# Opening section: transposes and first projections on unnormalised rows of the first two row tiles, with the RMS scale applied afterwards, and a new order for the first weight splits

A Trainium2 kernel in Tile, reviewed for correctness before it was run.

## The reference

~~~python
import math
import jax, jax.numpy as jnp
from jax import lax
import numpy as np
D_MODEL = 1024
BATCH = 1
SEQ = 512
DEPTH = 1
D_CONV = 1024
CONV_K = 31
D_RNN = 1280
LRU_HEADS = 16
LRU_BLOCK = D_RNN // LRU_HEADS
LRU_CONV_K = 4
LRU_C = 8.0
D_FF = ((int(math.ceil(8 * D_MODEL / 3)) + 255) // 256) * 256
IN_SPLITS = (2 * D_CONV, D_RNN, D_RNN, D_MODEL, D_MODEL)
D_IN = sum(IN_SPLITS)
EPS = 1e-6
kernel_name = "hybrid_conformer_conv_rglru_gated_block"
def rmsnorm(x, g):
    xf = x.astype(jnp.float32)
    y = xf * lax.rsqrt(jnp.mean(xf * xf, axis=-1, keepdims=True) + EPS)
    return (y * g.astype(jnp.float32)).astype(x.dtype)
def layernorm(x, g, b):
    xf = x.astype(jnp.float32)
    mu = jnp.mean(xf, axis=-1, keepdims=True)
    xc = xf - mu
    var = jnp.mean(xc * xc, axis=-1, keepdims=True)
    y = xc * lax.rsqrt(var + EPS) * g.astype(jnp.float32) + b.astype(jnp.float32)
    return y.astype(x.dtype)
def causal_depthwise_conv(u, w, b):
    k, c = w.shape
    u_pad = jnp.pad(u, ((0, 0), (k - 1, 0), (0, 0)))
    y = lax.conv_general_dilated(
        u_pad, w[:, None, :].astype(u.dtype), window_strides=(1,), padding='VALID',
        dimension_numbers=('NWC', 'WIO', 'NWC'), feature_group_count=c)
    return y + b.astype(u.dtype)
def _linear_recurrence_combine(left, right):
    a1, b1 = left
    a2, b2 = right
    return a1 * a2, a2 * b1 + b2
def rg_lru(xb, wa, ba, wx, bx, lam):
    bsz, s, d = xb.shape
    xf = xb.astype(jnp.float32)
    xh = xf.reshape(bsz, s, LRU_HEADS, LRU_BLOCK)
    r = jax.nn.sigmoid(jnp.einsum('bshi,hij->bshj', xh, wa.astype(jnp.float32)).reshape(bsz, s, d)
                       + ba.astype(jnp.float32))
    i = jax.nn.sigmoid(jnp.einsum('bshi,hij->bshj', xh, wx.astype(jnp.float32)).reshape(bsz, s, d)
                       + bx.astype(jnp.float32))
    log_a = -LRU_C * r * jax.nn.softplus(-lam.astype(jnp.float32))
    a = jnp.exp(log_a)
    mult = jnp.sqrt(-jnp.expm1(2.0 * log_a))
    bterm = mult * (i * xf)
    _, h = lax.associative_scan(_linear_recurrence_combine, (a, bterm), axis=1)
    return h.astype(xb.dtype)
def setup_inputs(seed: int = 0) -> dict:
    key = jax.random.key(seed)
    ks = jax.random.split(key, 32)
    f32 = jnp.float32
    L = DEPTH
    def nrm(k, shape, fan_in, scale=1.0):
        return jax.random.normal(k, shape, f32) * (scale * fan_in ** -0.5)
    def small(k, shape, s=0.02):
        return jax.random.normal(k, shape, f32) * s
    x = jax.random.normal(ks[0], (BATCH, SEQ, D_MODEL), f32)
    a0 = jax.random.uniform(ks[16], (L, D_RNN), f32, 0.9, 0.999)
    lru_lambda = jnp.log(a0) - jnp.log1p(-a0)
    return {
        "x": x,
        "norm1_g": 1.0 + small(ks[1], (L, D_MODEL)),
        "w_in": nrm(ks[2], (L, D_MODEL, D_IN), D_MODEL),
        "b_in": small(ks[3], (L, D_IN)),
        "conv_dw_w": nrm(ks[4], (L, CONV_K, D_CONV), CONV_K),
        "conv_dw_b": small(ks[5], (L, D_CONV)),
        "conv_ln_g": 1.0 + small(ks[6], (L, D_CONV)),
        "conv_ln_b": small(ks[7], (L, D_CONV)),
        "conv_w_out": nrm(ks[8], (L, D_CONV, D_MODEL), D_CONV),
        "conv_b_out": small(ks[9], (L, D_MODEL)),
        "lru_conv_w": nrm(ks[10], (L, LRU_CONV_K, D_RNN), LRU_CONV_K),
        "lru_conv_b": small(ks[11], (L, D_RNN)),
        "lru_wa": nrm(ks[12], (L, LRU_HEADS, LRU_BLOCK, LRU_BLOCK), LRU_BLOCK),
        "lru_ba": small(ks[13], (L, D_RNN)),
        "lru_wx": nrm(ks[14], (L, LRU_HEADS, LRU_BLOCK, LRU_BLOCK), LRU_BLOCK),
        "lru_bx": small(ks[15], (L, D_RNN)),
        "lru_lambda": lru_lambda,
        "lru_w_out": nrm(ks[17], (L, D_RNN, D_MODEL), D_RNN),
        "w_mix_out": nrm(ks[18], (L, D_MODEL, D_MODEL), D_MODEL),
        "norm2_g": 1.0 + small(ks[19], (L, D_MODEL)),
        "ffn_w1": nrm(ks[20], (L, D_MODEL, D_FF), D_MODEL),
        "ffn_w3": nrm(ks[21], (L, D_MODEL, D_FF), D_MODEL),
        "ffn_w2": nrm(ks[22], (L, D_FF, D_MODEL), D_FF),
        "norm_f_g": 1.0 + small(ks[23], (D_MODEL,)),
    }
def reference(x, norm1_g, w_in, b_in, conv_dw_w, conv_dw_b, conv_ln_g, conv_ln_b,
              conv_w_out, conv_b_out, lru_conv_w, lru_conv_b, lru_wa, lru_ba, lru_wx,
              lru_bx, lru_lambda, lru_w_out, w_mix_out, norm2_g, ffn_w1, ffn_w3, ffn_w2,
              norm_f_g):
    split_idx = list(np.cumsum(IN_SPLITS)[:-1])
    for l in range(DEPTH):
        h = rmsnorm(x, norm1_g[l])
        z = h @ w_in[l] + b_in[l]
        z_glu, z_rx, z_rg, z_ga, z_gb = jnp.split(z, split_idx, axis=-1)
        u = z_glu[..., :D_CONV] * jax.nn.sigmoid(z_glu[..., D_CONV:])
        u = causal_depthwise_conv(u, conv_dw_w[l], conv_dw_b[l])
        u = jax.nn.silu(layernorm(u, conv_ln_g[l], conv_ln_b[l]))
        y_a = u @ conv_w_out[l] + conv_b_out[l]
        xb = causal_depthwise_conv(z_rx, lru_conv_w[l], lru_conv_b[l])
        hb = rg_lru(xb, lru_wa[l], lru_ba[l], lru_wx[l], lru_bx[l], lru_lambda[l])
        y_b = (hb * jax.nn.gelu(z_rg, approximate=True)) @ lru_w_out[l]
        m = jax.nn.sigmoid(z_ga) * y_a + jax.nn.sigmoid(z_gb) * y_b
        x = x + m @ w_mix_out[l]
        h = rmsnorm(x, norm2_g[l])
        x = x + (jax.nn.silu(h @ ffn_w1[l]) * (h @ ffn_w3[l])) @ ffn_w2[l]
    return rmsnorm(x, norm_f_g)
_drawn_inputs = setup_inputs
def setup_inputs(seed=0):
    import zlib
    import numpy as np
    out = dict(_drawn_inputs(seed))
    spreads = {}
    factors = {'norm1_g': 5.179,
     'b_in': 2.971,
     'conv_dw_b': 16.362,
     'conv_ln_g': 40.078,
     'conv_ln_b': 42.212,
     'conv_b_out': 30.379,
     'lru_conv_b': 11.073,
     'lru_ba': 41.321,
     'lru_bx': 35.742,
     'norm2_g': 16.303,
     'norm_f_g': 24.489}
    for name, (base, spread) in spreads.items():
        noise = np.random.default_rng([zlib.crc32(name.encode()), seed]).standard_normal(out[name].shape)
        drawn = base * np.exp(spread * noise) if base else spread * noise
        out[name] = __import__('jax').numpy.asarray(drawn.astype(out[name].dtype))
    for name, factor in factors.items():
        out[name] = (out[name] * factor).astype(out[name].dtype)
    return out
~~~

## The kernel before

This version passed the check below.

Parts that the change does not touch are left out, as marked.

~~~python
from contextlib import ExitStack, nullcontext
import concourse.bass as bass
import concourse.tile as tile
from concourse import mybir
from concourse.masks import make_identity
from concourse._compat import with_exitstack
F32 = mybir.dt.float32
F32R = mybir.dt.float32r
AF = mybir.ActivationFunctionType
ALU = mybir.AluOpType
P = 128
T = 512
D = 1024
DC = 1024
DR = 1280
DF = 2816
KC = 31
KL = 4
EPS = 1e-6
LRU_C = 8.0
NH, HB = 16, 80
NT = T // P
ND = D // P
NR = DR // P
NF = DF // P
SLOTS, SHORT = 63, 5
RAW = 4
HL = 5
AHEAD = 4
BEHIND = 5
WARM = 13
PACK = HB // 2
ROWS_G = HB + PACK
MEAN_LAG, LAG = 9, 7
LANE_IN, LANE_OUT, XB_LAG, STEP_ROOM, LOAD_AHEAD, GATE_LAG = 3, 0, 1, 8.3, 2, 2
PIECES = 3
OUT_PIECES = {0: "1", 1: "111", 2: "01", 3: "11", 4: "111", 5: "101", 6: "111", 7: "111", 8: "101", 9: "101", 10: "100"}
SEVEN = (1, 2, 3, 4, 5, 6, 7, 8, 9, 10)
BEGUN, BEGUN_LATER = (1, 2), (3,)
SUMS_AT, SUMS_STEP, SUMS_LAG, STORE_LAG = 3, 3, 2, 2
STORED_LAG = 3
SUMS_DENSE, SUMS_OWN, SUMS_EACH = 22, 40, (56, 68)
F_LATE, F_AT, OUT_MIX, MIX_LATE_LAG, LATE_LAG = 2, 6, 1, 2, 8
OUT_IN = 0
KEPT = {2: 1, 3: 2, 4: 3, 5: 4, 6: 5, 7: 6, 8: 7, 9: 7, 10: 7}
ROWS = [
# ... lines 47 to 49 left out
    ("conv_dw_w", 248),
]
def head_rows(h):
    c0, c1, out = HB * h, HB * h + HB, []
    while c0 < c1:
        n = min(c1, P * (c0 // P + 1)) - c0
        out.append((c0 // P, c0 % P, c0 - HB * h, n))
        c0 += n
    return out
@with_exitstack
def tile_block(ctx, tc, a, out):
    nc = tc.nc
    pool = lambda name, bufs, **k: ctx.enter_context(tc.tile_pool(name=name, bufs=bufs, **k))
    consts = pool("consts", 1)
    raws = pool("raws", RAW)
    hls = pool("hls", HL)
    wsums = pool("wsums", PIECES)
    psum = pool("psum", 6, space=bass.MemoryType.PSUM)
    psum2 = pool("psum2", 2, space=bass.MemoryType.PSUM)
    def tiles(tag, bufs):
        p_ = pool(tag, bufs)
        return lambda name, dtype=F32: p_.tile([P, T], dtype, tag=tag, name=name)
    longt, shortt = tiles("long", SLOTS), tiles("short", SHORT)
    def pairt(name, dtype=F32R):
        return longt(f"{name}h", dtype), longt(f"{name}l", dtype)
    def bank(name):
        return psum.tile([P, T], F32, tag="mm", name=name)
    def bank2(name):
        return psum2.tile([P, T], F32, tag="cv", name=name)
    vec, act, pe, pool_e = nc.vector, nc.scalar, nc.tensor, nc.gpsimd
    newest = {}
    put_off = []
    def sub(eng, o, x, y):
        return eng.tensor_tensor(out=o, in0=x, in1=y, op=ALU.subtract)
    def split_to(h, l, full, eng, copy=act.copy):
        copy(h, full)
        if eng is None:
            put_off.append((l, full, h.bitcast(F32)))
            return h, l
        last = sub(eng, l, full, h.bitcast(F32))
        newest["sub" if eng is pool_e else "low"] = last.ins
        return h, l
    def first_parts(h, l, full):
        for cs in (slice(0, T), slice(T, 2 * T)):
            (pool_e if cs.start else vec).tensor_copy(h[:, cs], full[:, cs])
            newest["sub"] = sub(pool_e, l[:, cs], full[:, cs], h[:, cs].bitcast(F32)).ins
        return h, l
    def copy_halves(h, full):
        act.copy(h[:, :T], full[:, :T])
        act.copy(h[:, T:], full[:, T:])
    def lows_put_off(behind):
        while put_off:
            with tc.issue_after(behind):
                sub(vec, *put_off.pop(0))
    def split(name, full, eng, p_=None, copy=act.copy):
        p_ = p_ or pairt(name)
        return split_to(*p_, full, eng, copy)
    chunks = []
    held = {}
    emitted = [0]
    loaded_raw = {}
    def wchunk(key, src, kt, cols, where="hl", lo=pool_e, after=None):
        chunks.append((key, src, kt, cols, where, lo, after))
    def load_chunk(i):
        key, src, kt, cols = chunks[i][:4]
        raw = raws.tile([P, 1024], F32, tag="raw", name=f"raw_{key}")
        if i == 0:
            for k in range(0, kt, 4):
                nc.sync.dma_start(raw[:, k * cols : (k + 4) * cols].rearrange("p (k n) -> p k n", k=4), src[:, k : k + 4, :])
        elif callable(src):
            src(raw)
        else:
            newest["load"] = newest["any"] = nc.sync.dma_start(raw[:, : kt * cols].rearrange("p (k n) -> p k n", k=kt), src).ins
        loaded_raw[i] = raw
    def emit_chunk():
        key, src, kt, cols, where, lo, after = chunks[emitted[0]]
        if emitted[0] not in loaded_raw:
            load_chunk(emitted[0])
        raw = loaded_raw.pop(emitted[0])
        emitted[0] += 1
        n = kt * cols
        rv = raw[:, :n]
        if where == "gate":
            hl = hls.tile([P, 2, 1024], F32R, tag="hl", name=f"hl_{key}")
            h = hl[:, 0, :n]
            after(rv, h)
            held[key] = h
        elif where == "hl":
            hl = hls.tile([P, 2, 1024], F32R, tag="hl", name=f"hl_{key}")
            if emitted[0] == 1:
                h, l = first_parts(hl[:, 0, :n], hl[:, 1, :n], rv)
            else:
                h, l = split_to(hl[:, 0, :n], hl[:, 1, :n], rv, lo, act.copy if emitted[0] > 2 else copy_halves)
            held[key] = (h.rearrange("p (k n) -> p k n", k=kt), l.rearrange("p (k n) -> p k n", k=kt))
        else:
            held[key] = [
                split_to(longt(f"{key}h{i}", F32R), longt(f"{key}l{i}", F32R), rv[:, i * T : (i + 1) * T], lo)
                for i in range(2)
            ]
    def emit_to(n):
        while emitted[0] < min(len(chunks), n):
            emit_chunk()
    def weights(key, ahead=AHEAD):
        i = next(i for i, c in enumerate(chunks) if c[0] == key)
        emit_to(i + 1 + ahead)
        newest["at"] = i
        return held.pop(key)
    w_in = a["w_in"][0].rearrange("(k p) n -> p k n", p=P)
    def w_in_chunk(m):
        wchunk(f"in{m}", w_in[:, :, m * P : (m + 1) * P], ND, P, lo=vec if len(chunks) == 1 else pool_e)
    GLU, RX, RG, GA, GB = 0, 16, 26, 36, 44
    gate_view = lambda v: v.rearrange("p (g e m n) -> p g e m n", g=2, e=2, m=2)
    def gate_chunk(q):
        def load(raw):
            v = gate_view(raw[:, :640])
            for g, name in enumerate(("lru_wa", "lru_wx")):
                w = a[name][0, 2 * q : 2 * q + 2]
                nc.sync.dma_start(v[PACK:ROWS_G, g, :, 0, :], w.rearrange("h r c -> r h c"))
                nc.sync.dma_start(v[:PACK, g].rearrange("p e m n -> p (e m) n"), w.rearrange("h (m r) c -> r (h m) c", m=2))
        def below(rv, h):
            x, y_ = (gate_view(v)[:ROWS_G] for v in (rv, h))
            act.copy(y_[:, :, :, 0, :], x[:, :, :, 0, :])
            sub(pool_e, y_[:, :, :, 1, :], x[:, :, :, 0, :], y_[:, :, :, 0, :].bitcast(F32))
            newest["sub"] = pool_e.tensor_copy(y_[:PACK, :, :, 1, :], x[:PACK, :, :, 1, :]).ins
        wchunk(f"gate{q}", load, 1, 640, where="gate", after=below)
    ORDER = """u0 u1 rx0 rx1 gb0 rx2 u2 gb1 h0 rx3 h1 h2 u3 rx4 h3 u4 h4 gb2 h5 rx5 h6 rg0 rx6 h7 u5 rx7 h8 gb3 rg1 rg2 rx8 h9 h10 rg3 gb4 u6 h11 rx9 h12 u7 h13 gb5 rg4 rg5 rg6 ga0 gb6 h14 ga1 gb7 ga2 rg7 h15 ga3 rg8 ga4 ga5 rg9 ga6 ga7""".split()
    ORDER = [(t.rstrip("0123456789"), int(t.lstrip("abcdefghijklmnopqrstuvwxyz"))) for t in ORDER]
# ... lines 177 to 186 left out
    for j in range(8):
        for hf in range(2):
            wchunk(f"lo{j}_{hf}", lru_out[:, 5 * hf : 5 * hf + 5, j * P : (j + 1) * P], 5, P, lo=vec)
    conv_out = a["conv_w_out"][0].rearrange("(k p) n -> p k n", p=P)
    for j in [0, 4, 1, 5, 2, 6, 3, 7]:
        wchunk(f"co{j}", conv_out[:, :, j * P : (j + 1) * P], ND, P, lo=vec)
    dram = ctx.enter_context(tc.tile_pool(name="dram", bufs=1, space=bass.MemoryType.DRAM))
    IN_PLACE = ("t2", "t1", "t4", "t3")
    class Quartered:
        def __init__(self, name, w, kh, lo, parts=(), step=None, on_pool=(), put_off=()):
            self.name, self.w, self.kh = name, w, kh
            self.step = step or 1
            self.tile = lambda k, i: k + kh * i if self.step == 1 else 2 * k + i
            self.parts = {n: [None] * kh for n in parts}
            self.all_sums = [dram.tile([P, 4, T], F32, tag=f"{name}t_{k}", name=f"{name}t_{k}") for k in range(kh)]
            self.sums = {(n, k): self.all_sums[k][:, i, :] for i, n in enumerate(IN_PLACE) if n not in parts for k in range(kh)}
            self.at = {}
            def quarter(n, k):
# ... lines 205 to 207 left out
                return w[:, self.tile(k, i), h * T : (h + 1) * T]
            def chunk(key, of):
                def load(raw_t):
                    for i, q in enumerate(of):
                        nc.sync.dma_start(raw_t[:, i * T : (i + 1) * T], quarter(*q))
                for i, q in enumerate(of):
                    self.at[q] = (f"{name}{key}", i)
                wchunk(f"{name}{key}", load, len(of), T, lo=None if key in put_off else pool_e if key in on_pool else lo)
            for p_ in (("b11", "t1", "b21"), ("t2", "t3", "b22"), ("t4",)):
                p_ = [n for n in p_ if n not in parts]
# ... lines 218 to 222 left out
        def order(self):
            return [self.tile(k, i) for k in range(self.kh) for i in range(2)]
        def get(self, k, *names, ahead=AHEAD):
            out = []
            for n in names:
# ... lines 228 to 237 left out
        def make_sums(self, k):
            q = [raws.tile([P, 1024], F32, tag="raw", name=f"{self.name}ws{k}_{i}") for i in range(2)]
            for i, v in enumerate(q):
                nc.sync.dma_start(v, self.w[:, self.tile(k, i), :])
            (q11, q12), (q21, q22) = ((v[:, :T], v[:, T:]) for v in q)
            sub(vec, q22, q22, q12)
            sub(vec, q12, q12, q11)
            vec.tensor_tensor(out=q11, in0=q22, in1=q11, op=ALU.add)
            sub(vec, q21, q21, q11)
            if not self.parts:
                for i, v in enumerate(q):
                    nc.sync.dma_start(self.all_sums[k][:, 2 * i : 2 * i + 2, :], v.rearrange("p (m n) -> p m n", m=2))
                return
            for n, v in (("t1", q12), ("t2", q11), ("t3", q22), ("t4", q21)):
                if n in self.parts:
                    self.parts[n][k] = split(f"{self.name}{n}{k}", v, vec)
                else:
                    nc.sync.dma_start(self.sums[n, k], v)
    mixq = Quartered("mx", a["w_mix_out"][0].rearrange("(k p) n -> p k n", p=P), ND // 2, vec, ("t1", "t4"), put_off=("b22_2",))
    w1 = a["ffn_w1"][0].rearrange("(k p) n -> p k n", p=P)
    w3 = a["ffn_w3"][0].rearrange("(k p) n -> p k n", p=P)
    KF = NF // 2
    f_sums = {k: dram.tile([P, 2, 2, 1024], F32, tag=f"fs{k}", name=f"fs{k}") for k in SEVEN}
# ... lines 261 to 263 left out
    WHERE = {
        "b21": ("b2", 0, True), "b22": ("b2", 1, False), "t2": ("t0", 0, True),
        "t1": ("t0", 1, False), "t3": ("t1", 1, True), "t4": ("t1", 0, False),
    }
    def f_both(n, k, lo=vec):
        def load(raw_t):
            for i, w_ in enumerate((w1, w3)):
                if n[0] == "b":
                    src = f_quarter(n, k, w_, 0, 4)
# ... lines 273 to 276 left out
        wchunk(f"f{n}_{k}", load, 8, P, lo=lo)
    def f_chunks(k, some=("b2", "t0", "t1")):
        for n in some:
            for i, w_ in enumerate((w1, w3)):
                if n == "b2":
                    src = w_[:, 4:8, 2 * k * P : 2 * (k + 1) * P]
# ... lines 283 to 292 left out
    def piece_load(name, halves, queue=nc.sync):
        raw = wsums.tile([P, 1024], F32, tag="wsum", name=f"fws{name}")
# ... lines 295 to 298 left out
    def piece_sums(raw, dest, eng):
# ... lines 300 to 306 left out
        eng.tensor_tensor(out=q11, in0=q22, in1=q11, op=ALU.add)
        sub(eng, q21, q21, q11)
    def piece_store(raw, dest, queue=nc.sync):
        if len(dest.shape) == 4:
            dest = dest.rearrange("p m k n -> p (m k) n")
        return queue.dma_start(dest, raw.rearrange("p (m n) -> p m n", n=256))
    def make_f_sums():
# ... lines 314 to 316 left out
        while todo or sums_due or stores_due:
# ... lines 318 to 322 left out
            if todo and n >= next_at and len(sums_due) + len(stores_due) + (n < stored[0] + STORED_LAG) < PIECES:
# ... lines 324 to 327 left out
                def sums(raw=raw, dest=dest, own=n >= SUMS_OWN):
                    with tc.issue_after(newest["sub"]):
                        piece_sums(raw, dest, pool_e)
                        if own:
                            piece_store(raw, dest, pool_e)
                            return
                    def stores():
# ... lines 335 to 343 left out
    for k in BEGUN:
        for n in ("b11", "b21"):
            f_both(n, k, pool_e if (n, k) == ("b11", 2) else None if k == BEGUN[0] else vec)
    for k in BEGUN:
        f_both("t4", k, vec if k == BEGUN[0] else pool_e)
    for k in range(KF):
        if k in BEGUN + BEGUN_LATER:
# ... lines 351 to 356 left out
        else:
            for j in (2 * k, 2 * k + 1):
                wchunk(f"f1_{j}", w1[:, :, j * P : (j + 1) * P], ND, P, lo=vec if j else pool_e)
                wchunk(f"f3_{j}", w3[:, :, j * P : (j + 1) * P], ND, P, lo=vec)
            if k + 1 in SEVEN:
                for j in BEGUN_LATER:
# ... lines 363 to 365 left out
    x2_kept = [[dram.tile([P, T], F32, tag=f"x2k{t}{h}", name=f"x2k{t}{h}") for h in range(2)] for t in range(NT)]
    n_rows = sum(n for _, n in ROWS)
    n_first = ROWS[0][1]
    par = consts.tile([P, n_rows], F32, name="par")
    row_at = lambda c: (0, c) if c < n_first else (1 + (c - n_first) // P, (c - n_first) % P)
    at, col, parts = 0, {}, []
    for name, n in ROWS:
# ... lines 373 to 380 left out
        at += n
    rowt = [longt(f"rows{b}") for b in range(row_at(n_rows - 1)[0] + 1)]
    heads_b = longt("rowsh")
    pool_e.memset(heads_b[: 2 * NH, :P], 0.0)
    def load_head_rows():
        for g, name in enumerate(("lru_ba", "lru_bx")):
            nc.sync.dma_start(heads_b[g * NH : (g + 1) * NH, :HB], a[name][0].rearrange("(h p) -> h p", p=HB))
    def load_rows(i, queue=nc.sync):
# ... lines 389 to 392 left out
    wide = [wsums.tile([P, 1024], F32, tag="wsum", name=f"x{t}") for t in range(PIECES)]
    xt = [[w[:, :T], w[:, T:]] for w in wide] + [[longt(f"x{t}{h}") for h in range(2)] for t in range(PIECES, NT)]
    def load_x(t):
        if t < PIECES:
# ... lines 397 to 400 left out
    eps_t = consts.tile([P, 1], F32, name="eps_t")
    vec.memset(eps_t, EPS)
    warm = consts.tile([P, 1], F32, name="warm")
    act.activation(warm, eps_t, AF.Sqrt)
    first = [i for i, (lo, _, _) in enumerate(parts) if lo < n_first]
    for i in first:
        load_rows(i, nc.scalar)
    bh = consts.tile([HB, 2 * NH], F32, name="bh")
    ident = consts.tile([P, P], F32, name="ident")
    make_identity(nc, ident)
    ones = consts.tile([P, P], F32, name="ones")
    vec.memset(ones, 1.0)
    onesr = consts.tile([P, P], F32R, name="onesr")
    act.copy(onesr, ones)
    wp = bank2("warm")
    for _ in range(WARM):
        pe.matmul(wp[:, :P], ones, ones, start=True, stop=True)
    load_x(0)
    load_x(1)
    def rows_turned(c0, c1):
        pt = bank2(f"par_ps{c0}")
        for c in range(c0, c1, P):
            m = min(P, c1 - c)
            pe.transpose(pt[:, c - c0 : c - c0 + m], rowt[row_at(c)[0]][:m, :P], ident[:m, :m])
        at = T - 2 * NH
        if c0:
            pe.transpose(pt[:, at:], heads_b[: 2 * NH, :P], ident[: 2 * NH, : 2 * NH])
        (vec.tensor_copy if c0 else act.copy)(par[:, c0:c1], pt[:, : c1 - c0])
        if c0:
            act.activation(bh, pt[:HB, at:], AF.Copy, scale=0.5)
    def pc(name, i):
        return par[:, col[name] + i : col[name] + i + 1]
    def mm3(ps, ws, xs, lo_last=False):
# ... lines 434 to 438 left out
        for l, r in (q for qs in three for q in qs):
            pe.matmul(ps, l, r, start=i == 0, stop=i == n - 1)
            i += 1
    def w_tiles(key, kt, ahead=AHEAD):
        h, l = weights(key, ahead)
        return [(h[:, k, :], l[:, k, :]) for k in range(kt)]
    stats = consts.tile([P, 3 * NT, 3], F32, name="stats")
    n_stats = [0]
    def rstd_mean(ss):
        vec.tensor_scalar(out=ss[:, 0:1], in0=ss[:, 0:1], scalar1=1.0 / D, scalar2=EPS, op0=ALU.mult, op1=ALU.add)
    def rstd_begin(half, junk, mean=True):
        i = n_stats[0]
        n_stats[0] += 1
        ss, r = stats[:, i, :2], stats[:, i, 2:3]
        act.activation(junk, half, AF.Square, accum_out=ss[:, 0:1])
        if mean:
            rstd_mean(ss)
        return ss, r
    def rstd_end(begun, half, junk, invert=True):
        ss, r = begun
        act.activation(junk, half, AF.Square, accum_out=ss[:, 1:2])
        newest["root"] = act.activation(r, ss[:, 1:2], AF.Sqrt, scale=1.0 / D, bias=ss[:, 0:1]).ins
        if invert:
            vec.reciprocal(r, r)
        return r
    def rstd_of(halves, junk, between=None):
        begun = rstd_begin(halves[0], junk[0])
        if between:
            between()
        return rstd_end(begun, halves[1], junk[1])
    def turn_half(name, rows, gname, dest, hf, bk, some):
        cs = slice(hf * 256, hf * 256 + 256)
        for c in some:
            ps = bk[c % len(bk)](f"{name}{hf}{c}")
            for t in range(2):
                src = rows[2 * hf + t][c // 4][:, (c % 4) * P : (c % 4 + 1) * P]
                pe.transpose(ps[:, t * P : (t + 1) * P], src, ident)
            g = pc(gname, c)
            h, l = (v[:, cs] for v in dest[c])
            last_h = act.activation(h, ps[:, :256], AF.Copy, scale=g)
            last = vec.scalar_tensor_tensor(out=l, in0=ps[:, :256], scalar=g, in1=h.bitcast(F32), op0=ALU.mult, op1=ALU.subtract)
        return last_h.ins, last.ins
    def spot(c, ps):
        return ((c % 4, c // 4 * 256), ((0, 1, 2, 0, 3, 4, 5, 3)[c], c in (3, 7) and 256))[len(ps) == 6]
    def turn_rows(t, ps, half=None):
        some = (range(ND), (0, 3, 1, 2, 4, 7, 5, 6))[len(ps) == 6]
        for c in some if half is None else some[4 * half : 4 * half + 4]:
            b, at = spot(c, ps)
            at += P * (t % 2)
            pe.transpose(ps[b][:, at : at + P], xt[t][c // 4][:, (c % 4) * P : (c % 4 + 1) * P], ident)
    def turned_parts(hf, ps, some=range(ND)):
        cs = slice(hf * 256, hf * 256 + 256)
        for c in some:
            g = pc("norm1_g", c)
            b, at = spot(c, ps)
            p_ = ps[b][:, at : at + 256]
            h, l = (v[:, cs] for v in h1p[c])
            act.activation(h, p_, AF.Copy, scale=g)
            vec.scalar_tensor_tensor(out=l, in0=p_, scalar=g, in1=h.bitcast(F32), op0=ALU.mult, op1=ALU.subtract)
    def parts_of(pair_tiles, cs=slice(0, T)):
        return [(h[:, cs], l[:, cs]) for h, l in pair_tiles]
    h1p = [pairt(f"h1{c}") for c in range(ND)]
    def half_sum(t):
        i = n_stats[0]
        n_stats[0] += 1
        ss, r = stats[:, i, :2], stats[:, i, 2:3]
        vec.tensor_tensor_reduce(out=shortt(f"n1j{t}1"), in0=xt[t][1], in1=xt[t][1], scale=1.0 / D, scalar=EPS, op0=ALU.mult, op1=ALU.add, accum_out=ss[:, 1:2])
        return ss, r
    def root(t, begun):
        ss, r = begun
        act.activation(shortt(f"n1j{t}0"), xt[t][0], AF.Square, accum_out=ss[:, 0:1])
        act.activation(r, ss[:, 0:1], AF.Sqrt, scale=1.0 / D, bias=ss[:, 1:2])
        return r
    def first_sums(t):
        return root(t, half_sum(t))
    def scale_half(t, h, r, on_act=False):
        if on_act:
            act.activation(xt[t][h], xt[t][h], AF.Copy, scale=r)
        else:
            vec.tensor_scalar(out=xt[t][h], in0=xt[t][h], scalar1=r, scalar2=None, op0=ALU.mult)
    HALVES = [slice(0, 256), slice(256, 512)]
    EARLY = 2
    EARLY_IN = [(GLU + j + 8 * o) for j in range(EARLY) for o in range(2)]
    early = []
    def early_first(between):
        m = EARLY_IN[0]
        early.append((m, w_tiles(f"in{m}", ND, 0), bank(f"z{m}")))
        _, ws, ps = early[0]
        order = [(0, 0), (0, 1), (1, 0), (0, 2), (1, 1), (0, 3), (1, 2), (2, 0), (2, 1), (2, 2), (0, 4), (2, 3), (1, 3), (0, 5)]
        order += [(1, 4), (0, 6), (1, 5), (2, 4), (0, 7), (2, 5), (2, 6), (1, 6), (2, 7), (1, 7)]
        xs = parts_of(h1p, HALVES[0])
        for n, (m, c) in enumerate(order):
            (wh, wl), (xh, xl) = ws[c], xs[c]
            l, r = ((wh, xh), (wh, xl), (wl, xh))[m]
            pe.matmul(ps[:, HALVES[0]], l, r, start=n == 0, stop=n == len(order) - 1)
            if n == 0:
                between()
    def early_mm(i, hf):
        m = EARLY_IN[i]
        if hf == 0:
            early.append((m, w_tiles(f"in{m}", ND, 0), bank(f"z{m}")))
        _, ws, ps = early[i]
        mm3(ps[:, HALVES[hf]], ws, parts_of(h1p, HALVES[hf]), lo_last=hf == 0)
    def early_whole(i):
        m = EARLY_IN[i]
        early.append((m, w_tiles(f"in{m}", ND, 0), bank(f"z{m}")))
        mm3(early[i][2], early[i][1], parts_of(h1p), lo_last=True)
    ET = mybir.EngineType
    with tc.manual_schedule(engines={ET.PE, ET.Activation, ET.DVE, ET.SP, ET.Pool}):
        turned = [(bank if q < 5 else bank2)(f"tx0{q}") for q in range(6)]
        r0 = first_sums(0)
        vec.reciprocal(r0, r0)
        r1 = first_sums(1)
        scale_half(0, 0, r0)
        turn_rows(0, turned, 0)
        scale_half(0, 1, r0, True)
        rows_turned(0, n_first)
        vec.reciprocal(r1, r1)
        scale_half(1, 0, r1)
        turn_rows(1, turned, 0)
        emit_to(1)
        scale_half(1, 1, r1)
        turn_rows(0, turned, 1)
        load_chunk(1)
        load_x(2)
        load_x(3)
        load_chunk(2)
        load_chunk(3)
        turned_parts(0, turned, range(4))
        early_first(lambda: (turn_rows(1, turned, 1), turned_parts(0, turned, range(4, ND))))
        r2 = half_sum(2)
        emit_to(2)
        root(2, r2)
        early_mm(1, 0)
        vec.reciprocal(r2[1], r2[1])
        junk = [shortt(f"n1j3{h}") for h in range(2)]
        r3 = rstd_begin(xt[3][0], junk[0])
        for h in range(2):
            scale_half(2, h, r2[1])
        turned = [(bank2, bank)[q // 2](f"tx1{q}") for q in range(4)]
        turn_rows(2, turned)
        r3 = rstd_end(r3, xt[3][1], junk[1])
        for h in range(2):
            scale_half(3, h, r3)
        emit_to(3)
        load_head_rows()
        for i in range(len(parts)):
            if i not in first:
                load_rows(i)
        turn_rows(3, turned)
        emit_to(4)
        turned_parts(1, turned)
        early_mm(2, 0)
        early_mm(0, 1)
        rows_turned(n_first, n_rows)
        for m, n in ((GLU, 16), (GB, 8)):
            cols = par[:, col["b_in"] + m : col["b_in"] + m + n]
            act.activation(cols, cols, AF.Copy, scale=0.5)
        for i in (1, 2):
            early_mm(i, 1)
        early_whole(3)
    h1 = parts_of(h1p)
    sm = consts.tile([P, 4, NR], F32, name="sm")
    c4, c8 = (consts.tile([P, NR], F32, name=n) for n in ("c4", "c8"))
    def decay_rates():
        lam = par[:, col["lru_lambda"] : col["lru_lambda"] + NR]
        ps = bank("sm")
        neg, ab, inv, po = (ps[:, i * NR : i * NR + NR] for i in range(4))
        lo, e, s, s2 = (sm[:, i, :] for i in range(4))
        vec.tensor_scalar(out=neg, in0=lam, scalar1=-1.0, scalar2=None, op0=ALU.mult)
        vec.tensor_tensor(out=ab, in0=lam, in1=neg, op=ALU.max)
        vec.tensor_scalar(out=lo, in0=neg, scalar1=0.0, scalar2=None, op0=ALU.max)
        act.activation(e, ab, AF.Exp, scale=-1.0)
        act.activation(inv, e, AF.Copy, bias=2.0)
        vec.reciprocal(inv, inv)
        vec.tensor_tensor(out=s, in0=inv, in1=e, op=ALU.mult)
        act.activation(s2, s, AF.Square)
        n_terms = 9
        act.activation(po, s2, AF.Copy, scale=1.0 / (2 * n_terms - 1))
        for k in range(n_terms - 2, 0, -1):
            vec.scalar_tensor_tensor(out=po, in0=po, scalar=1.0 / (2 * k + 1), in1=s2, op0=ALU.add, op1=ALU.mult)
        vec.scalar_tensor_tensor(out=po, in0=po, scalar=1.0, in1=s, op0=ALU.add, op1=ALU.mult)
        vec.scalar_tensor_tensor(out=po, in0=po, scalar=2.0, in1=lo, op0=ALU.mult, op1=ALU.add)
        vec.tensor_scalar(out=c8, in0=po, scalar1=-LRU_C / 2, scalar2=None, op0=ALU.mult)
        vec.tensor_scalar(out=c4, in0=po, scalar1=-LRU_C / 4, scalar2=None, op0=ALU.mult)
    def b_in(m):
        return pc("b_in", m)
    ready = {m: ps for m, _, ps in early}
    def in_mm(m):
        if m in ready:
            return ready.pop(m)
        ws = w_tiles(f"in{m}", ND, 0)
        ps = bank(f"z{m}")
        mm3(ps, ws, h1)
        return ps
    u, un, lanes, held_back = [], [], [], []
    ended, total = [], []
    at_step, room = [0], [0]
    def dw(c, s):
        return pc("conv_dw_w", (KC - 1 - s) * 8 + c)
    def conv_lane(k):
        for c in range(k, 8, 2):
# ... lines 641 to 646 left out
            for s in range(1, KC):
                vec.scalar_tensor_tensor(out=acc[:, s:], in0=u[c][:, : T - s], scalar=dw(c, s), in1=acc[:, s:], op0=ALU.mult, op1=ALU.add)
                yield True
            if len(ended) == 1:
                total.append(longt("lnmt"))
            if ended:
                vec.tensor_tensor(out=total[0], in0=total[0] if len(ended) > 1 else ended[0], in1=acc, op=ALU.add)
            ended.append(u[c])
            yield len(ended) > 1
            for _ in range(LANE_OUT):
                yield False
            act.copy(u[c], acc)
            yield False
    def column_mean(name, tot, scale):
        ps = bank2(f"{name}p")
        for i, v in enumerate(tot):
            pe.matmul(ps, onesr, v, start=i == 0, stop=i == 1)
        act.activation(ps, ps, AF.Copy, scale=scale)
        return ps
    def conv_norm():
        tot = split("lnms", total[0], vec)
        yield True
        for _ in range(MEAN_LAG):
            yield True
        mean = column_mean("lnm", tot, 1.0 / DC)
        yield True
        tot = bank2("lnvt")
        for c in range(8):
            sub(vec, u[c], u[c], mean)
            q = tot if c == 0 else shortt(f"sq{c}")
            act.activation(q, u[c], AF.Square)
            yield True
            if c:
                vec.tensor_tensor(out=tot, in0=tot, in1=q, op=ALU.add)
                yield True
        tot = split("lnvs", tot, vec)
        yield True
        for _ in range(LAG):
            yield True
        rs = column_mean("lnv", tot, 1.0 / DC)
        act.activation(rs, rs, AF.Sqrt, bias=eps_t)
        vec.reciprocal(rs, rs)
        for _ in range(6):
            yield True
        for c in range(8):
            vec.tensor_tensor(out=u[c], in0=u[c], in1=rs, op=ALU.mult)
            yield True
            act.activation(u[c], u[c], AF.Silu, scale=pc("conv_ln_g", c), bias=pc("conv_ln_b", c))
            un.append(split(f"un{c}", u[c], vec))
            yield True
    lanes += [conv_lane(0), conv_lane(1)]
    norm = conv_norm()
    def beside_one():
        for _ in range(4 * len(lanes)):
# ... lines 701 to 704 left out
            if made:
                return True
            if not lanes:
                break
# ... lines 709 to 748 left out
    def glu(j, pv, pg):
        act.activation(pv, pv, AF.Identity, scale=0.5, bias=b_in(GLU + j))
        sg = shortt(f"sg{j}")
        act.activation(sg, pg, AF.Tanh, scale=0.5, bias=b_in(GLU + 8 + j))
        yield 0
        uj = longt(f"u{j}")
        stt(out=uj, in0=sg, scalar=1.0, in1=pv, op0=ALU.add, op1=ALU.mult)
        u.append(uj)
    xb, xbp = {}, {}
    def rx(j, ps):
        act.activation(ps, ps, AF.Identity, bias=b_in(RX + j))
        o = longt(f"xb{j}")
        lw = lambda s: pc("lru_conv_w", (KL - 1 - s) * NR + j)
        act.activation(o, ps, AF.Identity, scale=lw(0), bias=pc("lru_conv_b", j))
        yield 0
# ... lines 764 to 767 left out
        yield XB_LAG
        act.copy(xbp[j][0], o)
        yield 0
        yield 0
        room[0] -= 1.5
        newest["sub"] = sub(pool_e, xbp[j][1], o, xbp[j][0].bitcast(F32)).ins
        later(move(ext_in, j), 1)
        if j == 0:
# ... lines 776 to 822 left out
    def gates(j):
        th, i_ = (turned_back.pop((j, g)) for g in range(2))
        r_ = bank(f"gr{j}")
        A = longt(f"ea{j}")
# ... lines 827 to 928 left out
    LO, HI = HALVES
    class Sevenfold:
# ... lines 931 to 946 left out
        def pair(self, k, ua, va):
# ... lines 948 to 957 left out
            self.ops.append((u_, sp, e, va))
        def product(self, banks, i, x_, w_, start, stop, again=False, cs=slice(0, T)):
            (xh, xl), (wh, wl) = x_, w_
            ts = slice(i * P, (i + 1) * P)
            for n, (l_, r_) in enumerate(((xh, wh), (xh, wl), (xl, wh))):
                pe.matmul(banks[i][:, cs], l_[:, ts], r_[:, cs], start=start and n == 0, stop=stop and n == 2, skip_group_check=again)
        def run(self, sums, begun, end):
# ... lines 965 to 989 left out
            def second(k, wb22, wt2, wt3):
# ... lines 991 to 994 left out
                for r, i in order:
                    self.product(todo[r][0], i, *todo[r][1:], r != 1 and k == 0, ends, r == 1)
            def third(i, ks, closing=kh - 1, cs=slice(0, T), banks=None, opening=None):
                for k in ks:
                    self.product(banks or r1, i, quarter(late[k][1], HI), *get(k, "t4"), k == opening, k == closing, not banks, cs)
# ... lines 1000 to 1012 left out
    for n, j in enumerate(mixq.order()):
# ... lines 1014 to 1018 left out
        m7.tile(j, lambda cs, dst: add(dst, o[:, cs], yb[j][:, cs]))
# ... lines 1020 to 1033 left out
    f_full = []
    def full(dst, c, cs):
        newest["full"] = pool_e.tensor_tensor(out=dst, in0=h2p[c][0][:, cs].bitcast(F32), in1=h2p[c][1][:, cs].bitcast(F32), op=ALU.add).ins
    def mix_end(second, plus, r1, r2, r7, third):
        made = []
        def store():
# ... lines 1040 to 1047 left out
        def scale(t, i, r):
            newest["scaled"] = vec.tensor_scalar(out=sc[t][i], in0=x2[t][i], scalar1=r, scalar2=None, op0=ALU.mult).ins
        def scaled(t, h, some=(0, 1)):
            r = rstd_end(begun[t], x2[t][h], sc[t][h])
            for i in range(2):
# ... lines 1053 to 1114 left out
    def ffn_out(j, p1, p3):
# ... lines 1116 to 1119 left out
        o7.tile(j, make)
# ... lines 1121 to 1124 left out
    def f_inputs():
        for k in range(4):
# ... lines 1127 to 1136 left out
            for n, p_, cs in (("s1", s12, LO), ("s2", s12, HI), ("s3", s34, LO), ("s4", s34, HI)):
                f_in[n].append(tuple(v[:, cs] for v in p_))
    def f_product(k, got, ps, x_, w_, again=False, ahead=AHEAD, between=None):
        both = w_ == "b11" or k in BEGUN + BEGUN_LATER and w_ not in ("t2", "t1")
        n, e, first = WHERE.get(w_, (None,) * 3)
# ... lines 1142 to 1165 left out
    class Seven:
        def __init__(self, k):
            self.k, self.got, self.c21 = k, {}, None
            self.uv = longt(f"ou{k}"), longt(f"ov{k}")
        def half(self, bank_2=bank2, between=None, **kw):
            k = self.k
            self.r1, self.r2 = bank(f"fr1_{k}"), bank_2(f"fr2_{k}")
# ... lines 1173 to 1175 left out
            f_product(k, self.got, self.r2, "a12", "b21", between=between, **kw)
        def copy(self):
            self.c11 = shortt(f"c11_{self.k}")
            act.copy(self.c11, self.r1)
# ... lines 1180 to 1296 left out
    def finish(t):
        o = [shortt(f"of{t}{i}") for i in range(2)]
        def scaled(i):
            vec.tensor_tensor(out=o[i], in0=x2[t][i], in1=gf[i], op=ALU.mult)
        def between():
            for i in range(2):
                scaled(i)
# ... lines 1304 to 1308 left out
    def finish_both(plus, r1, third, ks):
        split = ks[-2]
        to = lambda cs, b_: add(x2[3][0][:, cs], b_[:, cs], x2[3][0][:, cs])
        with tc.manual_schedule(engines={ET.PE, ET.Activation, ET.DVE, ET.SP}):
# ... lines 1313 to 1345 left out
            nc.scalar.dma_start(o_nat[:, 3, T:], o[3][1])
    def out_end(second, plus, r1, r2, r7, third):
        kh, hold = outq.kh, 5
        second()
# ... lines 1350 to 1365 left out
_INS = [
# ... lines 1367 to 1371 left out
_OUTS = [((1, T, D), "float32")]
def kernel(**inputs):
# ... lines 1374 to 1380 left out
    for name in _INS:
        arr = _np.ascontiguousarray(inputs[name])
        arrays[f"in_{name}_dram"] = arr
        args[name] = nc.dram_tensor(f"in_{name}_dram", arr.shape, _mybir.dt.from_np(arr.dtype), kind="ExternalInput").ap()
    outs = [
        nc.dram_tensor(f"out_{i}_dram", shape, _mybir.dt.from_np(_np.dtype(dtype)), kind="ExternalOutput").ap()
# ... lines 1387 to 1393 left out
~~~

## The change

The change takes the RMS statistics of row tiles 0 and 1 off the path to the first matmuls. Raw rows are transposed and split at once, and the first-half products of three early projections run on unnormalised data. The reciprocal roots are then spread into a row-constant tile by two transposes. That tile scales the three finished PSUM halves and rebuilds the normalised high and low parts of `h1p` for all later projections. The first weight chunk's casts and subtractions are also interleaved with the split of the turned rows, and half of the second chunk's cast moves to GpSimd.

~~~diff
--- before.py
+++ after.py
@@ -88,16 +88,20 @@
             return h, l
         last = sub(eng, l, full, h.bitcast(F32))
         newest["sub" if eng is pool_e else "low"] = last.ins
         return h, l
+    first_steps = []
     def first_parts(h, l, full):
-        for cs in (slice(0, T), slice(T, 2 * T)):
-            (pool_e if cs.start else vec).tensor_copy(h[:, cs], full[:, cs])
+        def cast(cs):
+            vec.tensor_copy(h[:, cs], full[:, cs])
+        def low(cs):
             newest["sub"] = sub(pool_e, l[:, cs], full[:, cs], h[:, cs].bitcast(F32)).ins
+        for f in (cast, low):
+            first_steps.append([lambda f=f, cs=cs: f(cs) for cs in (slice(0, T), slice(T, 2 * T))])
         return h, l
     def copy_halves(h, full):
         act.copy(h[:, :T], full[:, :T])
-        act.copy(h[:, T:], full[:, T:])
+        pool_e.tensor_copy(h[:, T:], full[:, T:])
     def lows_put_off(behind):
         while put_off:
             with tc.issue_after(behind):
                 sub(vec, *put_off.pop(0))
@@ -485,17 +489,30 @@
         for c in some if half is None else some[4 * half : 4 * half + 4]:
             b, at = spot(c, ps)
             at += P * (t % 2)
             pe.transpose(ps[b][:, at : at + P], xt[t][c // 4][:, (c % 4) * P : (c % 4 + 1) * P], ident)
-    def turned_parts(hf, ps, some=range(ND)):
+    def turned_parts(hf, ps, some=range(ND), between={}):
         cs = slice(hf * 256, hf * 256 + 256)
         for c in some:
             g = pc("norm1_g", c)
             b, at = spot(c, ps)
             p_ = ps[b][:, at : at + 256]
             h, l = (v[:, cs] for v in h1p[c])
             act.activation(h, p_, AF.Copy, scale=g)
             vec.scalar_tensor_tensor(out=l, in0=p_, scalar=g, in1=h.bitcast(F32), op0=ALU.mult, op1=ALU.subtract)
+            for f in between.get(c, ()):
+                f()
+    def norm_sum(c):
+        h, l = (v[:, HALVES[0]].bitcast(F32) for v in h1p[c])
+        hn = shortt(f"hn{c}")[:, HALVES[0]]
+        vec.tensor_tensor(out=hn, in0=h, in1=l, op=ALU.add)
+        return hn
+    def norm_scale(c, hn, by):
+        vec.tensor_tensor(out=hn, in0=hn, in1=by, op=ALU.mult)
+        act.copy(h1p[c][0][:, HALVES[0]], hn)
+    def norm_low(c, hn):
+        h, l = (v[:, HALVES[0]] for v in h1p[c])
+        sub(vec, l, hn, h.bitcast(F32))
     def parts_of(pair_tiles, cs=slice(0, T)):
         return [(h[:, cs], l[:, cs]) for h, l in pair_tiles]
     h1p = [pairt(f"h1{c}") for c in range(ND)]
     def half_sum(t):
@@ -519,27 +536,28 @@
     HALVES = [slice(0, 256), slice(256, 512)]
     EARLY = 2
     EARLY_IN = [(GLU + j + 8 * o) for j in range(EARLY) for o in range(2)]
     early = []
-    def early_first(between):
+    def early_first():
         m = EARLY_IN[0]
         early.append((m, w_tiles(f"in{m}", ND, 0), bank(f"z{m}")))
         _, ws, ps = early[0]
-        order = [(0, 0), (0, 1), (1, 0), (0, 2), (1, 1), (0, 3), (1, 2), (2, 0), (2, 1), (2, 2), (0, 4), (2, 3), (1, 3), (0, 5)]
-        order += [(1, 4), (0, 6), (1, 5), (2, 4), (0, 7), (2, 5), (2, 6), (1, 6), (2, 7), (1, 7)]
+        order = [(0, 0), (0, 1), (0, 2), (1, 0), (0, 3), (1, 1), (0, 4), (0, 5), (2, 0), (1, 2), (2, 1), (0, 6), (2, 2), (1, 3)]
+        order += [(0, 7), (2, 3), (1, 4), (1, 5), (2, 4), (2, 5), (1, 6), (2, 6), (2, 7), (1, 7)]
         xs = parts_of(h1p, HALVES[0])
         for n, (m, c) in enumerate(order):
             (wh, wl), (xh, xl) = ws[c], xs[c]
             l, r = ((wh, xh), (wh, xl), (wl, xh))[m]
             pe.matmul(ps[:, HALVES[0]], l, r, start=n == 0, stop=n == len(order) - 1)
-            if n == 0:
-                between()
     def early_mm(i, hf):
         m = EARLY_IN[i]
         if hf == 0:
             early.append((m, w_tiles(f"in{m}", ND, 0), bank(f"z{m}")))
         _, ws, ps = early[i]
         mm3(ps[:, HALVES[hf]], ws, parts_of(h1p, HALVES[hf]), lo_last=hf == 0)
+    def early_scaled(i, by):
+        z = early[i][2][:, HALVES[0]]
+        vec.tensor_tensor(out=z, in0=z, in1=by, op=ALU.mult)
     def early_whole(i):
         m = EARLY_IN[i]
         early.append((m, w_tiles(f"in{m}", ND, 0), bank(f"z{m}")))
         mm3(early[i][2], early[i][1], parts_of(h1p), lo_last=True)
@@ -547,31 +565,29 @@
     with tc.manual_schedule(engines={ET.PE, ET.Activation, ET.DVE, ET.SP, ET.Pool}):
         turned = [(bank if q < 5 else bank2)(f"tx0{q}") for q in range(6)]
         r0 = first_sums(0)
         vec.reciprocal(r0, r0)
-        r1 = first_sums(1)
-        scale_half(0, 0, r0)
-        turn_rows(0, turned, 0)
-        scale_half(0, 1, r0, True)
+        turn_rows(0, turned)
         rows_turned(0, n_first)
-        vec.reciprocal(r1, r1)
-        scale_half(1, 0, r1)
-        turn_rows(1, turned, 0)
+        s1 = half_sum(1)
+        turn_rows(1, turned)
         emit_to(1)
-        scale_half(1, 1, r1)
-        turn_rows(0, turned, 1)
+        casts, lows = first_steps
+        casts[0]()
+        lows[0]()
         load_chunk(1)
         load_x(2)
         load_x(3)
         load_chunk(2)
         load_chunk(3)
-        turned_parts(0, turned, range(4))
-        early_first(lambda: (turn_rows(1, turned, 1), turned_parts(0, turned, range(4, ND))))
+        turned_parts(0, turned, between={0: (casts[1], lows[1])})
+        early_first()
+        emit_to(2)
+        r1 = root(1, s1)
         r2 = half_sum(2)
-        emit_to(2)
         root(2, r2)
+        vec.reciprocal(r2[1], r2[1])
         early_mm(1, 0)
-        vec.reciprocal(r2[1], r2[1])
         junk = [shortt(f"n1j3{h}") for h in range(2)]
         r3 = rstd_begin(xt[3][0], junk[0])
         for h in range(2):
             scale_half(2, h, r2[1])
@@ -579,24 +595,44 @@
         turn_rows(2, turned)
         r3 = rstd_end(r3, xt[3][1], junk[1])
         for h in range(2):
             scale_half(3, h, r3)
-        emit_to(3)
+        vec.reciprocal(r1, r1)
+        spread = longt("rspread")
+        for t, r in enumerate((r0, r1)):
+            vec.tensor_scalar(out=spread[:, t * P : (t + 1) * P], in0=ones, scalar1=r, scalar2=None, op0=ALU.mult)
         load_head_rows()
         for i in range(len(parts)):
             if i not in first:
                 load_rows(i)
+        emit_to(3)
         turn_rows(3, turned)
-        emit_to(4)
+        rp = bank("rp")
+        for t in range(2):
+            pe.transpose(rp[:, t * P : (t + 1) * P], spread[:, t * P : (t + 1) * P], ident)
         turned_parts(1, turned)
         early_mm(2, 0)
+        by = longt("by")[:, HALVES[0]]
+        act.copy(by, rp[:, HALVES[0]])
+        emit_to(4)
         early_mm(0, 1)
+        hn = {}
+        for c in range(ND + 1):
+            if c < ND:
+                hn[c] = norm_sum(c)
+                norm_scale(c, hn[c], by)
+            if c:
+                norm_low(c - 1, hn[c - 1])
+            if c == 4:
+                early_scaled(0, by)
+        early_mm(1, 1)
         rows_turned(n_first, n_rows)
         for m, n in ((GLU, 16), (GB, 8)):
             cols = par[:, col["b_in"] + m : col["b_in"] + m + n]
             act.activation(cols, cols, AF.Copy, scale=0.5)
-        for i in (1, 2):
-            early_mm(i, 1)
+        early_scaled(1, by)
+        early_mm(2, 1)
+        early_scaled(2, by)
         early_whole(3)
     h1 = parts_of(h1p)
     sm = consts.tile([P, 4, NR], F32, name="sm")
     c4, c8 = (consts.tile([P, NR], F32, name=n) for n in ("c4", "c8"))
~~~

## The check

The check is the build for the chip, then a run in the instruction-level simulator with its race detector on. The run must end, and the outputs must be finite and agree with the reference within bounds. The ways it can end:

A. it passes
B. a data race: two accesses to the same memory (SBUF, PSUM or DRAM) that nothing orders, a PSUM bank conflict among them
C. a semaphore race: a wait that different increments can meet, or an increment or clear that is not ordered with a wait and can change what the wait sees
D. deadlock or hang: instructions wait on each other for ever, whether the build finds the cycle, the simulator stops, or the run times out
E. NaN or inf turns up in an output or on the way
F. wrong values: finite, but they differ from the reference by more than the check allows
G. a read of memory that was never written or still holds another tile's data, or an access out of bounds
H. the build refuses the kernel: no space, an operand or instruction that the hardware rules do not allow, or a check of the builder such as low-precision accumulation
I. the chip stops the program with an error

## The review, before the run

**Algebra of the late scale.** `spread[:, t * P : (t + 1) * P]` holds `ones * r_t`, with the token on the partition. The transpose gives `rp[i, t*128+j] = r_t[j]`, the same on every partition, with tokens along columns 0..255. `turn_rows` puts tile `t` at `at += P * (t % 2)`, so these are the columns of `HALVES[0]`. `z` has channels on partitions and tokens on columns, so `early_scaled` multiplies correctly. The bias enters later, in `glu`.

**Who sees unscaled data.** Half 0 of `h1p` is read raw by `early_first`, `early_mm(1, 0)` and `early_mm(2, 0)`. Their banks get `early_scaled(0)`, `(1)` and `(2)`, once each. `early_whole(3)` and every later `in_mm` are written after the rebuild loop. Half 1 still comes from rows scaled by `scale_half(2, …)` and `scale_half(3, …)`.

**Overwriting `h1p` in place.** This deserves the least trust. `act.copy(h1p[c][0][:, HALVES[0]], hn)` and `norm_low` overwrite operands of three matmul groups. All three groups precede the loop in the code, so the write-after-read edges point the right way. `norm_sum` reads old `h` and `l` before the copy, chained through `hn`. `norm_low(c - 1)` reads the new `h` after ACT's copy. Each rebuilt part is written as F32R, and the bitcasts are on inputs only.

**PSUM slots.**
- Tag `mm` has 6: five `tx0` banks and `z0` fill it. `z8` follows the reads in `turned_parts(0)`.
- `z0, z8, tx12, tx13, rp, z1` are six again. `z9` comes after `turned_parts(1)` and `act.copy(by, …)`, which free three.
- Tag `cv` has 2: `warm` and `tx05`, then `par_ps0` in the slot of `warm`. `tx10` and `tx11` follow, then the second parameter bank after `turned_parts(1)`.
- No release needs an instruction later on a waiting engine.

**PSUM bank sharing.** `early_scaled(i)` touches half 0 of a bank whose half 1 PE writes. It is always written after `early_mm(i, 1)`, so same-bank tracking orders DVE behind PE. The half 1 group's start flag clears written bits but keeps data, as the Trainium skill's PSUM page says. No later matmul accumulates there. Only one input of the multiply is in PSUM.

**SBUF slots.** `hn0..hn7` share 5 `short` slots. `norm_low(c - 1)` follows `norm_scale(c)`, so at most two are live, and the `n1j` scratch tiles end after one write. The long tag gains `rspread` and `by`, both dead by the end of the section. About 26 of 63 slots are in use there.

**Engine order for a cycle.** DVE waits on `by`, which needs ACT's copy of `rp`. That needs PE's transposes of `spread`, which need DVE work emitted earlier. PE's `early_mm(0, 1)` needs only `turned_parts(1)` and the `in0` parts. DVE reaches `early_scaled(0)` at `c == 4` with nothing in PE's queue waiting on it. No cycle.

**Deferred weight split.** `first_steps` gets two lists of two closures, with `f` and `cs` bound as defaults. `casts[0]` and `lows[0]` run after `emit_to(1)`, and the other two after `c == 0`. All four are emitted before `early_first`. The `in0` parts are therefore fully written, and PE waits for them.

**`copy_halves`.** ACT and GpSimd write disjoint halves, and the DVE subtraction reads both afterwards. GpSimd already cast F32 to F32R in the earlier version.

**Matmul order list.** 24 pairs: `m` = 0, 1, 2 each with `c` = 0..7 exactly once. Start and stop fall at the ends.

**Statistics.** `s1` takes row 1, and `root(1, s1)` returns the same `r`. `vec.reciprocal(r1, r1)` precedes `spread`, and `r0` is inverted earlier. Only columns 0..255 of `spread`, `rp` and `by` are written, and only those are read.

**Numerics.** Scaling after the sum is linear. `h + l` recovers the value to nearly fp32 before it is split again. Inputs are of order one, so leaving out the scale changes no ranges.

**Other readers of `xt`.** The old version overwrote all of `xt` with scaled rows, so the residual cannot have relied on tiles 0 and 1.

Chances: A 90%, B 2%, C 1%, D 3%, E 0.5%, F 2%, G 0.5%, H 1%, I 0%.
Forecast: A

## The result

The version passed the check.

## An earlier try

An earlier version of this change read memory that it had not written, or went out of bounds:

~~~text
RuntimeError: Attempt to read data for sbuf tensor hl_in0_213 (id: 45) accessed memory that's uninitialized
~~~

From that version to this one:

~~~diff
--- before.py
+++ after.py
@@ -568,25 +568,24 @@
         vec.reciprocal(r0, r0)
         turn_rows(0, turned)
         rows_turned(0, n_first)
         s1 = half_sum(1)
         turn_rows(1, turned)
         emit_to(1)
         casts, lows = first_steps
         casts[0]()
         lows[0]()
-        lows[1]()
         load_chunk(1)
         load_x(2)
         load_x(3)
         load_chunk(2)
         load_chunk(3)
-        turned_parts(0, turned, between={0: casts[1:]})
+        turned_parts(0, turned, between={0: (casts[1], lows[1])})
         early_first()
         emit_to(2)
         r1 = root(1, s1)
         r2 = half_sum(2)
         root(2, r2)
         vec.reciprocal(r2[1], r2[1])
         early_mm(1, 0)
         junk = [shortt(f"n1j3{h}") for h in range(2)]
         r3 = rstd_begin(xt[3][0], junk[0])
~~~

## Why

It passed, so the question is which orderings carried it. One was tested by a failure. The rest is argued from the code.

**The first weight split.** `first_parts` now only queues closures, so the order of the calls is the order of the accesses. `cast(cs)` writes `h[:, cs]` on the vector engine. `low(cs)` reads that half on GpSimd and writes `l[:, cs]`.

The earlier try called `lows[1]()` directly after `lows[0]()`, while the second cast sat in `between={0: casts[1:]}` inside the later `turned_parts`. The subtraction for columns `T..2T` therefore came before the cast that fills them. Dependencies are drawn from the order in which the code is traced. A read traced before its write gets no edge that makes it wait for that write; at most the later cast is made to wait for the read. The simulator stopped with "Attempt to read data for sbuf tensor hl_in0_213 … accessed memory that's uninitialized". The tensor fits: `h` and `l` of chunk `in0` are both views of its `hl` tile, and the unwritten part was `h[:, T:]`.

The passing version uses `between={0: (casts[1], lows[1])}`. `turned_parts` runs `for f in between.get(c, ()): f()`, so the cast is traced first and the subtraction waits for it. Both come before `early_first()`, whose matmuls read all of `in0`. The defaults in `lambda f=f, cs=cs: f(cs)` bind each closure to its own half. Without them all four would run the last function on the last half (not run).

**Raw half 0 of `h1p`, then overwritten.** `early_first()`, `early_mm(1, 0)` and `early_mm(2, 0)` read it raw. All three are traced before the rebuild loop, so `act.copy(h1p[c][0][:, HALVES[0]], hn)` and `norm_low` wait for those reads. `early_whole(3)` is traced after the loop and needs no late scale. Had `early_mm(2, 0)` stood after the loop, its product would have been scaled twice and gone wrong without an error (not run).

Inside the loop, `norm_sum(c)` reads both old parts before `norm_scale` replaces the high one. `norm_low(c - 1)` follows `norm_scale(c)`, so two `hn` tiles are live against `SHORT` = 5 slots.

**The three scaled banks.** `early_scaled(0, by)` comes after `early_mm(0, 1)`, and the other two likewise after their second halves. The vector engine's read and write of half 0 is thus traced behind the PE's writes to the same bank. The half 1 group begins with a start flag while half 0 holds a finished sum. According to the Trainium skill's page "PSUM — Partial Sum Buffer", that flag clears written bits and not data, so the sum survives.

**The scale itself.** `spread` has the token on the partition and, within each block of `P` columns, equal columns. Its two transposes put `r` of token `j` in column `j` on every partition, which matches `z` with tokens along columns 0..255. `vec.reciprocal(r1, r1)` precedes `spread`; `r0` is inverted near the start of the section. The row scale passes through the contraction over channels, and `b_in` is added later in `glu`.

**What is not settled.** Apart from the earlier try, no run leaves out or moves a part, so the other orderings are shown only to work together. The numerical margin is not printed. The body of `mm3` and the `ROWS` list are partly left out. The number of row tiles follows from `ROWS`, so the long-slot count rests on the build having accepted it.

## On a chip

A simulator pass does not show that the vector engine and the PE never meet in one PSUM bank at the chip's real timing; here that rests on the waits drawn from the code order. The Trainium skill's page "PSUM — Partial Sum Buffer" says such a meeting raises an error and spoils data. No chip run is shown, so the accuracy of the float32r splits there is also open.

## The review in hindsight

The forecast was right. The step nearest to the fault that really occurred is "`casts[0]` and `lows[0]` run after `emit_to(1)`, and the other two after `c == 0`. All four are emitted before `early_first`." It closed the readers in `early_first`.

It has one real gap. It did not say that `casts[1]` must stand before `lows[1]`, although moving `lows[1]` behind `casts[1]` is all that the passing version changes from the failing one. The tuple `(casts[1], lows[1])` shows it directly. The check against `early_first` alone would not have caught the earlier try: there, too, all four calls came before `early_first`.

The review named the overwriting of `h1p` as the place of least trust and gave an uninitialised read 0.5%. The earlier try failed at the deferred split; no run shown failed at the overwriting. The arguments on scaling once, PSUM slots, bank order and the `hn` slots hold up against the printed code and agree with the run.

## What to carry to other kernels

When a helper that wrote and then read a buffer is cut into closures called at several places, list the calls in the order they are traced and check that each read of a region comes after the write whose data it needs. It is not enough that all of them come before the final consumer. Automatic dependency tracking orders accesses as the code traces them, so it cannot repair a read placed ahead of its producer. The earlier try here failed in exactly that way, and the same calls in the right order passed.
